# A change to a kernel

A Trainium2 kernel in Tile. Each change is traced through the code before it is run; then its result is given, and at the end why.

## The inputs

From the reference program:

~~~python
D_MODEL = 1024
BATCH = 1
SEQ = 1024
DEPTH = 2
HEAD_DIM = 64
A_WIDTH = D_MODEL // 2
A_HEADS = A_WIDTH // HEAD_DIM
CHUNK = 128
B_WIDTH = D_MODEL // 2
CONV_WIDTH = 31
IN_WIDTH = 2 * A_WIDTH + 2 * B_WIDTH
ATTN_HEADS = D_MODEL // HEAD_DIM
DILATED_PATTERNS = ((128, 1), (512, 4), (2048, 16))
BLOCK = 128
ROPE_THETA = 10000.0
D_FF = 2816
FFN_CONV_WIDTH = 3
EPS = 1e-6
NEG = -1e30
kernel_name = 'hybrid_gmlp_conformer_dilated_attn_block'
_drawn_inputs = setup_inputs
def setup_inputs(seed: int = 0) -> dict:
    key = jax.random.key(seed)
    keys = iter(jax.random.split(key, 32))
    n_even = (DEPTH + 1) // 2
    n_odd = DEPTH // 2
    f32 = jnp.float32
    def nrm(shape, scale):
        return jax.random.normal(next(keys), shape, f32) * scale
    def gain(shape):
        return 1.0 + nrm(shape, 0.02)
    return {
        'x': nrm((BATCH, SEQ, D_MODEL), 1.0),
        'even_norm_g': gain((n_even, D_MODEL)),
        'even_w_in': nrm((n_even, D_MODEL, IN_WIDTH), D_MODEL ** -0.5),
        'even_b_in': nrm((n_even, IN_WIDTH), 0.02),
        'even_v_ln_g': gain((n_even, A_WIDTH)),
        'even_v_ln_b': nrm((n_even, A_WIDTH), 0.02),
        'even_w_s': nrm((n_even, A_HEADS, CHUNK, CHUNK), CHUNK ** -0.5),
        'even_b_s': gain((n_even, A_HEADS, CHUNK)),
        'even_conv_w': nrm((n_even, CONV_WIDTH, B_WIDTH), CONV_WIDTH ** -0.5),
        'even_conv_b': nrm((n_even, B_WIDTH), 0.02),
        'even_conv_ln_g': gain((n_even, B_WIDTH)),
        'even_conv_ln_b': nrm((n_even, B_WIDTH), 0.02),
        'even_w_out': nrm((n_even, A_WIDTH + B_WIDTH, D_MODEL), (A_WIDTH + B_WIDTH) ** -0.5),
        'odd_norm_g': gain((n_odd, D_MODEL)),
        'odd_w_qkv': nrm((n_odd, D_MODEL, 3 * D_MODEL), D_MODEL ** -0.5),
        'odd_w_o': nrm((n_odd, D_MODEL, D_MODEL), D_MODEL ** -0.5),
        'ffn_norm_g': gain((DEPTH, D_MODEL)),
        'ffn_w_up': nrm((DEPTH, D_MODEL, 2 * D_FF), D_MODEL ** -0.5),
        'ffn_conv_w': nrm((DEPTH, FFN_CONV_WIDTH, 2 * D_FF), FFN_CONV_WIDTH ** -0.5),
        'ffn_conv_b': nrm((DEPTH, 2 * D_FF), 0.02),
        'ffn_w_down': nrm((DEPTH, D_FF, D_MODEL), D_FF ** -0.5),
        'final_norm_g': gain((D_MODEL,)),
    }
def setup_inputs(seed=0):
    import zlib
    import numpy as np
    out = dict(_drawn_inputs(seed))
    spreads = {}
    factors = {'even_norm_g': 3.247,
     'even_b_in': 3.333,
     'even_v_ln_g': 8.0,
     'even_v_ln_b': 8.0,
     'even_b_s': 6.438,
     'even_conv_b': 3.103,
     'even_conv_ln_g': 5.223,
     'even_conv_ln_b': 6.072,
     'odd_norm_g': 8.0,
     'ffn_norm_g': 3.229,
     'ffn_conv_b': 3.214,
     'final_norm_g': 2.74}
    for name, (base, spread) in spreads.items():
        noise = np.random.default_rng([zlib.crc32(name.encode()), seed]).standard_normal(out[name].shape)
        drawn = base * np.exp(spread * noise) if base else spread * noise
        out[name] = jnp.asarray(drawn.astype(out[name].dtype))
    for name, factor in factors.items():
        out[name] = (out[name] * factor).astype(out[name].dtype)
    return out
~~~

## The kernel

This version passes the check below. Parts that the changes do not touch are left out, as marked.

~~~python
from collections import deque
from contextlib import ExitStack
import numpy as np
import concourse.bass as bass
import concourse.tile as tile
from concourse import mybir
from concourse.masks import make_identity
from concourse._compat import with_exitstack
F32 = mybir.dt.float32
F32R = mybir.dt.float32r
AF = mybir.ActivationFunctionType
ALU = mybir.AluOpType
P = 128
D = 1024
S = 1024
NT = S // P
KT = D // P
HALF = 512
DEPTH = 2
AW = 512
# ... lines 21 to 34 stand in the diff
V_LAG = 11
MIX_LAG = 8
# ... lines 37 to 43 stand in the diff
D_TAIL = 4
LEADS = (4, 6)
START_AT = 8
class Ticker:
    def __init__(self):
        self.t = 0
        self.due = {}
        self.hooks = []
    def after(self, n, fn, late=0):
        self.due.setdefault(self.t + n, []).append((late, len(self.due), fn))
    def tick(self, n=1):
        for _ in range(n):
            self.t += 1
            for _, _, fn in sorted(self.due.pop(self.t, []), key=lambda e: e[0]):
                fn()
            for h in self.hooks:
                h()
    def until(self, cond):
        guard = 0
        while not cond():
            self.tick()
            guard += 1
            assert guard < 10000
    def drain(self):
        while self.due:
            self.tick()
class Meter:
    def __init__(self, eng, fixed, per_elem):
        self.eng, self.fixed, self.per_elem = eng, fixed, per_elem
        self.backlog = 0.0
    def __getattr__(self, name):
        fn = getattr(self.eng, name)
        def call(*args, **kw):
            dst = kw["out"] if "out" in kw else args[name == "bn_stats"]
            n = 1
            for d in dst.shape[1:]:
                n *= d
            self.backlog += self.fixed + self.per_elem * n
            return fn(*args, **kw)
        return call
    def step(self, us):
        self.backlog = max(0.0, self.backlog - us)
@with_exitstack
def block_kernel(ctx, tc, io, out):
    nc = tc.nc
    ctx.enter_context(tc.manual_schedule())
    tk = Ticker()
    vec = Meter(nc.vector, 0.12, 1.06e-3)
    pool = Meter(nc.gpsimd, 0.12, 2.25e-3)
    tk.hooks.append(lambda: (vec.step(1.28), pool.step(1.3)))
    after, tick = tk.after, tk.tick
    cpool = ctx.enter_context(tc.tile_pool(name="cpool", bufs=1))
    smpool = ctx.enter_context(tc.tile_pool(name="smpool", bufs=6))
    hpool = ctx.enter_context(tc.tile_pool(name="hpool", bufs=H_TILES))
    spool = ctx.enter_context(tc.tile_pool(name="spool", bufs=S_TILES))
    pspool = ctx.enter_context(
        tc.tile_pool(name="pspool", bufs=8, space=bass.MemoryType.PSUM))
    dpool = ctx.enter_context(
        tc.tile_pool(name="dpool", bufs=1, space=bass.MemoryType.DRAM))
    uid = [0]
    def nm(base):
        uid[0] += 1
        return f"{base}_{uid[0]}"
    def stile(shape=(P, D), dt=F32, name="s"):
        return spool.tile(list(shape), dt, tag="s", name=nm(name))
    def bank(name="ps"):
        return pspool.tile([P, HALF], F32, tag="ps", name=nm(name))
    def htile(shape=(P, 2, D), dt=F32R, name="h"):
        return hpool.tile(list(shape), dt, tag="h", name=nm(name))
    def hpair(shape, name):
        t = htile([P, 2, int(np.prod(shape[1:]))], name=name)
        if len(shape) == 2:
            return t[:, 0, :], t[:, 1, :]
        a, b = shape[1:]
        return tuple(t[:, z, :].rearrange("p (a b) -> p a b", a=a, b=b) for z in range(2))
    ident = cpool.tile([P, P], F32, tag="ident", name="ident")
    make_identity(nc, ident)
    mhalf = cpool.tile([P, 4], F32, tag="mhalf", name="mhalf")
    nc.gpsimd.memset(mhalf, -0.5)
    def param(key, shape, l=None):
        t = cpool.tile(list(shape), F32, tag=key, name=nm(key))
        nc.sync.dma_start(t, io[key] if l is None else io[key][l])
# ... lines 126 to 131 left out
        (eng or vec).tensor_tensor(lo, src, f32v(hi), op=ALU.subtract)
# ... lines 133 to 135 left out
    class Weights:
        def __init__(self, groups):
# ... lines 138 to 141 left out
            self.raws = deque()
            self.parts = deque()
            self.lo_eng = None
        def fetch(self):
            if self.nf < len(self.items):
# ... lines 147 to 149 left out
                self.raws.append(raw)
        def split_next(self, now=False):
# ... lines 152 to 155 left out
            raw = self.raws.popleft()
# ... lines 157 to 165 left out
            self.parts.append((hi, lo))
        def take(self, spread, delay=0):
            n = self.sizes[self.gi]
            self.gi += 1
            while len(self.parts) < n:
                self.split_next(True)
            ws = [self.parts.popleft() for _ in range(n)]
            if self.gi < len(self.sizes):
                left = self.sizes[self.gi] - len(self.parts)
                for i in range(left):
# ... lines 176 to 185 left out
    def inv_sqrt_newton(sm, v, y0, t, y):
# ... lines 187 to 192 left out
        vec.tensor_scalar(sm[:, t], sm[:, t], -0.5, 1.5, op0=ALU.mult, op1=ALU.add)
# ... lines 194 to 203 left out
    class Normed:
# ... lines 205 to 217 left out
        def wait(self, t):
            tk.until(lambda: self.done[t] == 4)
            return self.at(t)
        def wait_tile(self, i):
            tk.until(lambda: self.done[i // 4] > i % 4)
            return self.at(i // 4)
    def rms_start(x_t):
# ... lines 225 to 227 left out
        def mean():
            vec.tensor_scalar(sm[:, 1:2], sm[:, 0:1], 1.0 / D, EPS,
                              op0=ALU.mult, op1=ALU.add)
# ... lines 231 to 234 left out
    def rms_scale(xn, sm, x_t, gb, on_pool):
        if on_pool:
            nc.scalar.activation(xn, x_t, AF.Copy, scale=sm[:, 4:5])
# ... lines 238 to 241 left out
    def norm_tile(i, x_t, gb, hT, on_pool, start=False):
# ... lines 243 to 249 left out
        def d():
            st["ps"] = []
            for b in range(2):
# ... lines 253 to 256 left out
                st["ps"].append(ps)
        def e():
            c0 = (i % 4) * P
            src = st["ps"]
            if hT.raw is not None:
                hT.raw[i] = r = stile([P, 2, HALF], name="xr")
                for b, ps in enumerate(src):
                    nc.scalar.copy(r[:, b, :], ps)
                src = [r[:, b, :] for b in range(2)]
            for b, ps in enumerate(src):
                hh, hl = hT.block(i // 4, b)
                v = ps.rearrange("p (k t) -> p k t", k=4)
                split(v, hh[:, :, c0:c0 + P], hl[:, :, c0:c0 + P])
            hT.done[i // 4] += 1
        if start:
            after(1, a, 3)
            after(2, lambda: st["mean"](), 1)
            after(3, c)
            after(3, d)
            after(4, e, 2)
            return
        after(1, a)
        after(2, lambda: st["mean"]())
        after(3, c)
        after(4 + extra, d)
        after(5 + extra, e)
    def first_half(hT, ws, outs):
        for q in range(2):
            x = hT.wait_tile(2 * q + 1)
            cs = slice(q * 256, q * 256 + 256)
            for n, (wh, wl) in enumerate(ws):
                whv = wh.rearrange("p (k c) -> p k c", k=KT)
                wlv = wl.rearrange("p (k c) -> p k c", k=KT)
                if q == 0:
                    outs[(n, 0)] = bank("psu")
                for k in range(KT):
                    mm3(outs[(n, 0)][:, cs], (whv[:, k, :], wlv[:, k, :]),
                        x(k, cs), k == 0, k == KT - 1)
                    if k % 4 == 3:
                        yield
    def up_units(hT, ws, outs, done=None, early=False):
        if early:
            yield from first_half(hT, ws, outs)
            for n in range(len(ws)):
                after(1, lambda n=n: done(n, 0))
        for t in range(1 if early else 0, 2):
            x = hT.wait(t)
            for n, (wh, wl) in enumerate(ws):
                whv = wh.rearrange("p (k c) -> p k c", k=KT)
                wlv = wl.rearrange("p (k c) -> p k c", k=KT)
                ps = bank("psu")
                outs[(n, t)] = ps
                for k in range(KT):
                    mm3(ps, (whv[:, k, :], wlv[:, k, :]), x(k), k == 0, k == KT - 1)
                    if k == KT - 1 and done is not None:
                        after(1, lambda n=n, t=t: done(n, t))
                    if k % 2 == 1:
                        yield
    def drive(gen):
        for _ in gen:
            tick()
    def down_units(acts, ws, xs, then=None, to=None):
        to = to or xs
        n = len(ws)
        for i in range(NT):
            for t in range(2):
                sl = slice(t * HALF, (t + 1) * HALF)
                ps = bank("psd")
                for j in range(n):
                    ah, al = acts[j]
                    mm3(ps, (ah(i), al(i)), (ws[j][0][:, sl], ws[j][1][:, sl]),
                        j == 0, j == n - 1)
                    if j % 2 == 1 and j < n - 1:
                        yield
                after(1, lambda i=i, sl=sl, ps=ps: vec.tensor_tensor(
                    to[i][:, sl], ps, xs[i][:, sl], op=ALU.add))
                yield
            if then is not None:
                after(1, lambda i=i: then(i))
    def down_group(*args, **kw):
        drive(down_units(*args, **kw))
# ... lines 338 to 388 stand in the diff
            def done(n, t, c=c, outs=outs, st=st):
                if n != 1:
                    return
                sl = slice(t * HALF, (t + 1) * HALF)
                if t == 0:
                    st["sig"], st["h"] = stile(name="sig"), stile(name="h")
                nc.scalar.activation(st["sig"][:, sl], outs[(1, t)], AF.Sigmoid,
                                     bias=b_in[:, 12 + c:13 + c])
                vec.scalar_tensor_tensor(
                    st["h"][:, sl], outs[(0, t)], b_in[:, 8 + c:9 + c], st["sig"][:, sl],
                    op0=ALU.add, op1=ALU.mult)
                if t == 1:
                    queue_conv(c, st["h"])
            drive(up_units(hT, weights.take(3, 0 if c else W_DELAY), outs, done, c == 0))
        vgb = stile([P, 2, AW], name="vgb")
        vbi = stile([P, 2, AW], name="vbi")
        for r in range(2):
            nc.sync.dma_start(vgb[:, r, :], io["vln"][r:r + 1, :].partition_broadcast(P))
        nc.sync.dma_start(vbi[:, 0, :], io["b_v"][0:1, :].partition_broadcast(P))
        vhs = [(stile([P, NT, P], F32R, name="vh"), stile([P, NT, P], F32R, name="vl"))
               for _ in range(NC4)]
        v_done = [0]
        v_tmp = [None]
        def v_chain(i, ps):
            if i % 2 == 0:
                v_tmp[0] = stile([P, 2, AW], name="vn")
            sm = smpool.tile([P, 16], F32, tag="sm2", name=nm("sm2"), bufs=3)
            z = y = v_tmp[0][:, i % 2, :]
            def a():
                vec.tensor_tensor(z, ps, vbi[:, 0, :], op=ALU.add)
                nc.scalar.activation(z, z, AF.Gelu_apprx_tanh)
            def b():
                vec.bn_stats(sm[:, 0:6], z)
                vec.bn_aggr(sm[:, 6:8], sm[:, 0:6])
                vec.tensor_scalar_add(sm[:, 8:9], sm[:, 7:8], EPS)
                inv_sqrt_seed(sm, col(8), col(9))
            def c():
                inv_sqrt_newton(sm, col(8), col(9), col(10), col(11))
                vec.tensor_scalar(y, z, sm[:, 6:7], sm[:, 11:12],
                                        op0=ALU.subtract, op1=ALU.mult)
                pool.tensor_tensor(y, y, vgb[:, 0, :], op=ALU.mult)
                pool.tensor_tensor(y, y, vgb[:, 1, :], op=ALU.add)
            def d():
                for p4 in range(NC4):
                    hi_of(vhs[p4][0][:, i, :], y[:, p4 * P:(p4 + 1) * P])
                for p4 in range(NC4):
                    lo_of(vhs[p4][1][:, i, :], y[:, p4 * P:(p4 + 1) * P], vhs[p4][0][:, i, :])
                v_done[0] += 1
            after(1, a)
            after(2, b)
            after(4, c, -1)
            after(V_LAG, d)
# ... lines 441 to 447 stand in the diff
            ps = bank("psv")
            for k in range(KT):
                wh, wl = ws[k // 2]
                sl = slice((k % 2) * AW, (k % 2 + 1) * AW)
                mm3(ps, x(k, cs), (wh[:, sl], wl[:, sl]), k == 0, k == KT - 1)
                if k % 2 == 1:
# ... lines 454 to 460 stand in the diff
            out=wsT_r, in_=wsT_r, compare_op=ALU.is_ge, fill=0.0, base=0,
            pattern=[[0, A_HEADS], [1, P]], channel_multiplier=-1)
        wsh = stile([P, A_HEADS, P], F32R, name="wsh")
        wsl = stile([P, A_HEADS, P], F32R, name="wsl")
        after(4, lambda: split(wsT_r, wsh, wsl))
        us = {}
        yas = {}
        def mix_pair(c):
            st = {}
            def a():
                vh, vl = vhs[c]
                st["ps"] = []
                for e in range(2):
                    hh = 2 * c + e
                    ps = bank("psm")
                    ch = slice(e * HD, (e + 1) * HD)
                    mm3(ps, (wsh[:, hh, :], wsl[:, hh, :]), (vh[:, :, ch], vl[:, :, ch]),
                        True, True)
                    st["ps"].append(ps)
            def b():
                st["mixed"] = mixed = stile([P, NT, P], name="mixed")
                for e in range(2):
                    hh = 2 * c + e
                    nc.scalar.activation(
                        mixed[:, :, e * HD:(e + 1) * HD],
                        st["ps"][e].rearrange("p (c d) -> p c d", d=HD),
                        AF.Identity, bias=bs[:, hh:hh + 1])
            def d():
                st["pt"] = []
                for t in range(2):
                    pt = bank("pst")
                    for i in range(4):
                        nc.tensor.transpose(pt[:, i * P:(i + 1) * P],
                                            st["mixed"][:, 4 * t + i, :], ident)
                    st["pt"].append(pt)
            def e():
                u = us[c]
                for t in range(2):
                    sl = slice(t * HALF, (t + 1) * HALF)
                    vec.tensor_tensor(u[:, sl], st["pt"][t], u[:, sl], op=ALU.mult)
                yh, yl = hpair([P, S], "ya")
                split(u, yh, yl)
                yas[c] = tok_view(yh, yl)
            after(MIX_LAG + 1, a)
            after(MIX_LAG + 2, b)
            after(MIX_LAG + 4, d)
            after(MIX_LAG + 5, e)
        for c in range(NC4):
            outs = {}
            def done(n, t, c=c, outs=outs):
                if t == 0:
                    us[c] = stile(name="u")
                sl = slice(t * HALF, (t + 1) * HALF)
                nc.scalar.activation(us[c][:, sl], outs[(0, t)], AF.Gelu_apprx_tanh,
                                     bias=b_in[:, c:c + 1])
                if t == 1:
                    mix_pair(c)
            drive(up_units(hT, weights.take(2), outs, done))
        weights.lo_eng = None
        ybs = {}
        def yb_chain(t):
            yns = [None] * 4
            sm = smpool.tile([P, 48], F32, tag="sm4", name=nm("sm4"), bufs=1)
            st = {"ps": []}
            def turn(q):
                i = 4 * t + q
                ps = bank("psc")
                for c in range(NC4):
                    nc.tensor.transpose(ps[:, c * P:(c + 1) * P],
                                        accs[c][:, i * P:(i + 1) * P], ident)
                st["ps"].append(ps)
            def stats(q):
                vec.bn_stats(sm[:, 6 * q:6 * q + 6], st["ps"][q])
                vec.bn_aggr(sm[:, 24 + 2 * q:26 + 2 * q], sm[:, 6 * q:6 * q + 6])
            def inv():
                var = sm[:, 24:32].rearrange("p (q e) -> p q e", e=2)[:, :, 1]
                vec.tensor_scalar_add(sm[:, 32:36], var, EPS)
                inv_sqrt_seed(sm, slice(32, 36), slice(36, 40))
            def root():
                inv_sqrt_newton(sm, slice(32, 36), slice(36, 40), slice(40, 44), slice(44, 48))
                mean = sm[:, 24:32].rearrange("p (q e) -> p q e", e=2)[:, :, 0]
                vec.scalar_tensor_tensor(sm[:, 32:36], mean, -1.0, sm[:, 44:48],
                                         op0=ALU.mult, op1=ALU.mult)
            def rows(q):
                if q % 2 == 0:
                    st["yn"] = stile([P, 2, AW], name="yn")
                yns[q] = yn = st["yn"][:, q % 2, :]
                nc.scalar.activation(yn, st["ps"][q], AF.Identity,
                                     bias=sm[:, 32 + q:33 + q], scale=sm[:, 44 + q:45 + q])
            def back(cp):
                yb = stile([P, 2, HALF], name="yb")
                pbs = []
                for e in range(2):
                    c = 2 * cp + e
                    pb = bank("psb")
                    for q in range(4):
                        nc.tensor.transpose(pb[:, q * P:(q + 1) * P],
                                            yns[q][:, c * P:(c + 1) * P], ident)
                    pbs.append(pb)
                def act():
                    for e in range(2):
                        c = 2 * cp + e
                        nc.scalar.activation(yb[:, e, :], pbs[e], AF.Silu,
                                             bias=clnb[:, c:c + 1], scale=clng[:, c:c + 1])
                def spl():
                    yh = stile([P, 2, HALF], F32R, name="ybh")
                    yl = stile([P, 2, HALF], F32R, name="ybl")
                    split(yb, yh, yl)
                    ybs[(t, cp)] = (yh, yl)
                after(1, act)
                after(2, spl)
            for q in range(4):
                after(1 + q // 2, lambda q=q: turn(q))
                after(2 + q // 2, lambda q=q: stats(q), 1)
            after(4, inv)
            after(5, root)
            for q in range(4):
                after(6 + q // 2, lambda q=q: rows(q))
# ... lines 579 to 585 stand in the diff
                started.append(tk.t)
                yb_chain(0)
                after(4, lambda: yb_chain(1))
        tk.hooks.append(yb_hook)
        xb = [htile([P, 2, D], F32, "x") for _ in range(2)]
        xs = [xb[i // 2][:, i % 2, :] for i in range(4)] + [stile(name="x") for _ in range(4)]
        for i in range(NT):
            nc.sync.dma_start(xs[i], x_src[i * P:(i + 1) * P, :])
        for ks in ((0, 1), (2, 3)):
            tk.until(lambda: all(k in yas for k in ks))
            down_group([yas[k] for k in ks], weights.take(4), xs)
        tk.until(lambda: len(ybs) == 4)
        tk.hooks.remove(background)
        tk.hooks.remove(yb_hook)
        def yb_view(c):
            def pick(part):
                return lambda i: ybs[(i // 4, c // 2)][part][
                    :, c % 2, (i % 4) * P:(i % 4 + 1) * P]
            return pick(0), pick(1)
        late()
        down_group([yb_view(k) for k in range(NC4)], weights.take(4), xs, then(xs))
    def act_dram(l):
        return dpool.tile([NPAIR, P, S], F32, tag=f"act{l}", name=f"act{l}")
    def ffn_up(l, acts):
        fcw = param("fcw", [P, 2 * NPAIR, 3], l)
        fcb = param("fcb", [P, 2 * NPAIR], l)
        raws = {}
        first = []
        def fetch(j):
            if j < NPAIR:
                raws[j] = (stile(name="wr"), stile(name="wr"))
                for n in range(2):
                    src = io["w_up"][l, j + n * NPAIR].rearrange("p k c -> p (k c)")
                    nc.sync.dma_start(raws[j][n], src)
        def base(y, c, m, sl):
            nc.scalar.activation(y[:, sl], c, AF.Identity, bias=fcb[:, m:m + 1],
                                 scale=fcw[:, m, 2:3])
        def taps(y, c, before, m, sl):
            for tap in (1, 0):
                s = 2 - tap
                w = fcw[:, m, tap:tap + 1]
                o = sl.start
                if before is not None:
                    vec.scalar_tensor_tensor(
                        y[:, o:o + s], before[:, HALF - s:], w, y[:, o:o + s],
                        op0=ALU.mult, op1=ALU.add)
                vec.scalar_tensor_tensor(
                    y[:, o + s:o + HALF], c[:, :HALF - s], w, y[:, o + s:o + HALF],
                    op0=ALU.mult, op1=ALU.add)
        halves = (slice(0, HALF), slice(HALF, S))
        class Conv:
            def __init__(self, j):
                self.j, self.y, self.c, self.n = j, {}, {}, 0
            def put(self, n, t, c):
                if n not in self.y:
                    self.y[n] = stile(name="y")
                m = self.j + n * NPAIR
                self.c[(n, t)] = c
                base(self.y[n], c, m, halves[t])
                taps(self.y[n], c, self.c.get((n, 0)) if t else None, m, halves[t])
                self.n += 1
                if n == 0 and t == 1:
                    after(3, lambda: nc.scalar.activation(self.y[0], self.y[0], AF.Silu))
                if self.n == 4:
                    after(6, self.gate)
            def gate(self):
                vec.tensor_tensor(self.y[1], self.y[0], self.y[1], op=ALU.mult)
                after(1, lambda: nc.sync.dma_start(acts[self.j], self.y[1]))
        def view(part):
            return part.rearrange("p (k c) -> p k c", k=4)
        def start():
            fetch(0)
            def part():
                hi, lo = stile(dt=F32R, name="wh"), stile(dt=F32R, name="wl")
                raw = raws[0][len(first)]
                hi_of(hi, raw)
                after(1, lambda hi=hi, lo=lo, raw=raw: lo_of(lo, raw, hi))
                first.append((hi, lo))
            after(START_AT, part)
            after(START_AT + 2, part)
            after(START_AT + 4, lambda: fetch(1))
        def plain(hT):
            tk.until(lambda: len(first) == 2 and 1 in raws)
# ... lines 669 to 676 left out
        def plan(j, lead, lag=0):
# ... lines 678 to 685 left out
            def sums():
# ... lines 687 to 689 left out
                pool.tensor_tensor(s12[:, 0, :], v[:, 0, :], v[:, 1, :], op=ALU.add)
# ... lines 691 to 720 left out
        tails = deque()
# ... lines 722 to 736 left out
        class Pair:
            def __init__(self, j, hT):
                self.hT, self.o, self.cv, self.sn = hT, prep[j], Conv(j), {}
            def part(self, key, e):
                return self.o[key][0][:, e, :], self.o[key][1][:, e, :]
            def snap(self, key):
                self.sn[key] = stile([P, HALF], name="sn")
                nc.scalar.copy(self.sn[key], self.b)
            def p12(self, late=0):
# ... lines 746 to 749 left out
                def c11():
                    vec.tensor_tensor(self.a, self.a, self.sn["p1"], op=ALU.add)
# ... lines 752 to 756 left out
            def p57(self):
# ... lines 758 to 761 left out
                def c22():
                    self.e = bank("pse")
                    vec.tensor_tensor(self.e, self.c, self.sn["u3"], op=ALU.add)
                    self.sn["e"] = self.e
                after(2, c22)
            def p4(self):
                tk.until(lambda: "u3" in self.sn)
# ... lines 769 to 771 left out
            def p3(self):
                tk.until(lambda: "e" in self.sn and "s4" in self.o)
                hl = self.o["s4"]
                product(self.c, (hl[:, 0, :], hl[:, 1, :]), self.hT.block(1, 1), False, True)
                def c12():
                    vec.tensor_tensor(self.c, self.c, self.sn["u2"], op=ALU.add)
                    after(1, lambda: self.cv.put(0, 1, self.c))
                after(1, c12)
        def run(hT):
# ... lines 781 to 806 left out
            tails.extend((two.p4, two.p3))
            for j in range(3, NPAIR):
# ... lines 809 to 814 left out
                while tails:
                    tails.popleft()()
                p.p6()
                p.p57()
                tails.extend((p.p4, p.p3))
            return tails
        return start, run
    def ffn_down(l, acts, x_src, tails, then, late):
# ... lines 823 to 846 left out
        todo_f, todo_p = deque(steps), deque(steps)
        def ahead(n_f, n_p, done):
            while todo_f and len(steps) - len(todo_f) < done + n_f:
                fetch(*todo_f.popleft())
            while todo_p and len(steps) - len(todo_p) < done + n_p:
                part(*todo_p.popleft())
# ... lines 853 to 861 left out
        def finish(p, i, banks):
            t = 4 * p + i
            for h in range(2):
                sl = slice(h * HALF, (h + 1) * HALF)
                vec.tensor_tensor(xs[t][:, sl], banks[h], xs[t][:, sl], op=ALU.add)
# ... lines 867 to 870 left out
        while tails:
            tails.popleft()()
        done = 0
        for p in range(2):
# ... lines 875 to 882 left out
            for k, i in order:
                if k > seen:
# ... lines 885 to 892 left out
                    tk.until(lambda: (p, k) in w_op)
# ... lines 894 to 901 left out
    def attention(x_dram, hT, then, late):
        o_dram = dpool.tile([KT, P, S], F32, tag="o_dram", name="o_dram")
        l_dram = dpool.tile([KT, 16, P], F32, tag="l_dram", name="l_dram")
# ... lines 905 to 917 left out
        def lazy(name):
            box = []
            def get():
                if not box:
                    box.append(stile(name=name))
                return box[0]
            return get
        def rotate(raw, fin):
# ... lines 926 to 936 left out
            def add():
                vec.tensor_tensor(raw(), raw(), st["sw"], op=ALU.add)
# ... lines 939 to 947 left out
            after(8, add)
# ... lines 949 to 956 left out
        def prepare(hp):
            sets[hp] = {}
            def fin_k(kh, kl):
                k2 = [(hpair([P, S], "k") if e or hp % 2 else (stile(dt=F32R, name="k"), stile(dt=F32R, name="k")))
# ... lines 961 to 991 left out
        def scores(hp, e, qi, p):
# ... lines 993 to 1000 left out
            for a, w in ((0, min(n, cut)), (cut, n - cut)):
# ... lines 1002 to 1007 left out
                pss.append((a, w, ps))
            def top():
                for a, w, ps in pss:
                    vec.tensor_tensor_reduce(
                        out=p[:, a:a + w], in0=ps[:, :w],
                        in1=mask[:, S - n + a:S - n + a + w],
                        op0=ALU.add, op1=ALU.max, scale=1.0,
# ... lines 1015 to 1018 left out
            def ex():
                c = e * 8 + qi
                nc.scalar.activation(p, p, AF.Exp, bias=sm[:, 2:3], scale=0.125,
# ... lines 1022 to 1033 left out
        for (hp, e, j), gi in first.items():
            s_at.setdefault(gi - LEAD, []).append((hp, e, j, 0))
            s_at.setdefault(gi - LEAD + 1, []).append((hp, e, j, 1))
        ptiles = {}
        def do_scores(hp, e, j, odd):
            n0, n1 = P * (2 * j + 1), P * (2 * j + 2)
            if not odd:
                if n0 + n1 <= S:
# ... lines 1042 to 1070 left out
        def value(hp, e, j, g):
# ... lines 1072 to 1085 left out
            if j in (2, 1) and g == j:
# ... lines 1087 to 1089 left out
                def ev():
                    vec.tensor_tensor(o, po[HD:P, :], o, op=ALU.add)
# ... lines 1092 to 1124 left out
        def o_split(hp, o):
            oh, ol = hpair([P, S], "o")
# ... lines 1127 to 1137 left out
        def all_units():
# ... lines 1139 to 1148 left out
            for i in range(NT):
                xs.append(xb[i // 2][:, i % 2, :] if i < 4 else stile(name="x"))
                after(1, lambda i=i: nc.sync.dma_start(xs[i], x_dram[i * P:(i + 1) * P, :]))
            while any(k not in o_acts for k in O_GROUPS[0]):
# ... lines 1153 to 1157 left out
        def feed(n):
            state["want"] += n
            while state["done"] < state["want"] and not state["end"]:
# ... lines 1161 to 1165 left out
        while state["done"] < n_units * AHEAD:
            feed(1)
            tick()
        tk.until(lambda: "v" in sets[0])
# ... lines 1170 to 1175 left out
        for gi, step in enumerate(steps):
            hp = step[0]
            for a in s_at.get(gi, ()):
                tk.until(lambda: "q" in sets[a[0]])
# ... lines 1180 to 1195 left out
        while not state["end"]:
# ... lines 1197 to 1199 left out
        for n, ks in enumerate(O_GROUPS[1:]):
            tk.until(lambda: all(k in o_acts for k in ks))
            if ks is O_GROUPS[-1]:
                late()
            down_group([o_acts[k] for k in ks], weights.take(4), xs if n == 0 else xn,
                       then(xn) if ks is O_GROUPS[-1] else None, to=xn)
# ... lines 1206 to 1208 left out
    def mix_groups():
        w_in = [io["w_in"][m].rearrange("p k c -> p (k c)") for m in range(16)]
        g = [[w_in[8 + c], w_in[12 + c]] for c in range(NC4)]
        g += [[io["w_v"][k] for k in range(4)]]
        g += [[w_in[c]] for c in range(NC4)]
# ... lines 1214 to 1222 left out
    x_drams = {ph: dpool.tile([S, D], F32, tag=f"x_{ph}", name=f"x_{ph}")
# ... lines 1224 to 1233 left out
    def final(xs):
        gb = load_gain(4)
        def f(i):
# ... lines 1237 to 1243 left out
            def mean():
                vec.tensor_scalar(sm[:, 6:7], sm[:, 0:1], 1.0 / D, EPS,
                                  op0=ALU.mult, op1=ALU.add)
                vec.scalar_tensor_tensor(sm[:, 1:2], sm[:, 5:6], 1.0 / D, sm[:, 6:7],
                                         op0=ALU.mult, op1=ALU.add)
# ... lines 1249 to 1262 left out
    for i in range(NT):
        xt = stile(name="x0")
        nc.sync.dma_start(xt, io["x"][i * P:(i + 1) * P, :])
        xs.append(xt)
# ... lines 1267 to 1272 left out
    cw = param("cw", [P, NC4, CONV_W])
    cb = param("cb", [P, NC4])
    clng = param("clng", [P, NC4])
    clnb = param("clnb", [P, NC4])
# ... lines 1277 to 1282 left out
    tk.until(lambda: hT.done[0] >= 2 and len(weights.parts) == 2)
# ... lines 1284 to 1311 left out
    tk.drain()
def shape_constants():
    d = np.arange(P)[:, None] + (S - P) - np.arange(S)[None, :]
# ... lines 1315 to 1319 left out
    ang = np.arange(S, dtype=np.float32)[None, :] * inv[:, None]
# ... lines 1321 to 1325 left out
def layout(i):
# ... lines 1327 to 1335 left out
    a = {
# ... lines 1337 to 1346 left out
        "cw": i["even_conv_w"][0].reshape(CONV_W, NC4, P).transpose(2, 1, 0),
# ... lines 1348 to 1359 left out
def kernel(**inputs):
# ... lines 1361 to 1371 left out
    out = nc.dram_tensor("out_0_dram", (S, D), F32, kind="ExternalOutput").ap()
# ... lines 1373 to 1375 left out
    return r.results[0]["out_0_dram"].reshape(1, S, D)
~~~

## The check

Each version is built for the chip and then run in the instruction-level simulator with its race detector on. The run must end, and the outputs must be finite and agree with the reference within bounds. A version can fail by a data race, a semaphore race, a deadlock, NaN or inf, wrong values, a read of memory that it has not written, or a refusal by the build. The simulator fills memory that was never written with NaN and refuses most reads of bytes that still belong to an earlier tile. Tile gives a tile its slot at its first write; tiles of one tag take their slots in the order in which the code first writes them, while other ready work may be reordered; a deadlock over slots is found when the kernel is built. The race detector takes semaphore waits and drains, with what follows from them, as order. Queue order serves between TensorE's matmuls and transposes, except in the row-tile case below; on another engine it does not order a compute instruction's write after an earlier compute instruction's read, whatever the distance. It also counts as data races, when nothing orders them, two engines on one PSUM bank and 32-partition quadrant, reads included; two matmuls from different row tiles of one tiling mode into one bank and quadrant; and two Pool instructions in which different Q7 cores both read or both write the same 16 partitions, the cores being counted from each operand's start partition. A wait on an engine's compute instruction covers its earlier compute instructions. Most reads of SBUF or PSUM bytes last written under another tensor's name are refused, padding included.

## Change 1, to the kernel above

~~~diff
--- before.py
+++ after.py
@@ -21,14 +21,15 @@
 NC4 = AW // P
 A_HEADS = 8
 CONV_W = 31
-POOL_TAPS = (0, 10, 11, 19)
 HD = 64
 D_FF = 2816
 NPAIR = D_FF // P
 EPS = 1e-6
 NEG = -1e30
 O_GROUPS = ((0, 1, 2), (3, 4), (5, 6, 7))
-OWN_ACC = (2, 3)
+DMA_TAPS = (0, 13, 14, 15)
+DMA_PACE = 2
+DMA_STEPS = 5
 NORM_POOL = 6
 N_EXTRA = 4
 N_EXTRA2 = 2
@@ -37,7 +38,7 @@
 W_AT = 6
 W_DELAY = 6
 U_AHEAD = 16
-V_SLACK = [1.0, 0]
+V_SLACK = 1.0
 LAST_RATE = 0.6
 H_TILES = 14
 S_TILES = 23
@@ -338,51 +339,54 @@
     def tok_view(hi, lo):
         return (lambda i: hi[:, i * P:(i + 1) * P], lambda i: lo[:, i * P:(i + 1) * P])
     def mix(x_src, hT, then, late):
-        accs, pool_todo, conv_todo = [], deque(), deque()
-        counts = {}
-        slack = [1.1, 1.5]
+        accs, conv_todo = [], deque()
+        dma_todo, dma_last = {}, {}
+        left = [0]
+        slack = [1.1]
         def queue_conv(c, h):
             acc = stile(name="acc")
             accs.append(acc)
+            side = stile(name="side") if DMA_TAPS[c] else None
             nc.scalar.activation(acc, h, AF.Identity, bias=cb[:, c:c + 1],
                                  scale=cw[:, c, CONV_W - 1:CONV_W])
-            n = POOL_TAPS[c]
-            counts[c] = n
-            own = c in OWN_ACC
-            side = []
-            def pool_tap(j):
+            taps = list(range(CONV_W - 2, -1, -1))
+            n = DMA_TAPS[c]
+            left[0] += n
+            def dma_tap(j):
                 s = CONV_W - 1 - j
-                if own and not side:
-                    side.append(stile(name="side"))
-                    pool.memset(side[0][:, :s], 0.0)
-                    nc.scalar.activation(side[0][:, s:], h[:, :S - s], AF.Copy,
+                if len(dma_todo[c]) == n - 1:
+                    pool.memset(side[:, :s], 0.0)
+                    nc.scalar.activation(side[:, s:], h[:, :S - s], AF.Copy,
                                          scale=cw[:, c, j:j + 1])
-                else:
-                    to = side[0] if own else acc
-                    t = stile(name="tap")
-                    nc.scalar.activation(t, h, AF.Copy, scale=cw[:, c, j:j + 1])
-                    pool.tensor_tensor(to[:, s:], t[:, :S - s], to[:, s:], op=ALU.add)
-                counts[c] -= 1
+                    left[0] -= 1
+                    return
+                t = stile(name="tap")
+                nc.scalar.activation(t, h, AF.Copy, scale=cw[:, c, j:j + 1])
+                def add():
+                    nc.gpsimd.dma_start(side[:, s:], t[:, :S - s], accum_op=ALU.add)
+                    left[0] -= 1
+                    if not dma_todo[c]:
+                        after(DMA_STEPS, lambda: conv_todo.append(lambda: vec.tensor_tensor(
+                            acc, side, acc, op=ALU.add)))
+                        after(DMA_STEPS, lambda: left.__setitem__(0, left[0] - 1))
+                after(1, add)
             def dve_tap(j):
                 s = CONV_W - 1 - j
                 vec.scalar_tensor_tensor(
                     acc[:, s:], h[:, :S - s], cw[:, c, j:j + 1], acc[:, s:],
                     op0=ALU.mult, op1=ALU.add)
-            def ready():
-                return counts[c] == 0
-            taps = list(range(CONV_W - 2, -1, -1))
-            for j in taps[:n]:
-                pool_todo.append(lambda j=j: pool_tap(j))
-            for j in taps[n:]:
-                conv_todo.append(((lambda: True) if own else ready, lambda j=j: dve_tap(j)))
-            if own:
-                conv_todo.append((ready, lambda: vec.tensor_tensor(
-                    acc, side[0], acc, op=ALU.add)))
+            left[0] += n > 0
+            dma_todo[c] = deque(lambda j=j: dma_tap(j) for j in taps[:n])
+            dma_last[c] = tk.t
+            conv_todo.extend(lambda j=j: dve_tap(j) for j in taps[n:])
         def background():
-            while pool_todo and pool.backlog < slack[1]:
-                pool_todo.popleft()()
-            while conv_todo and vec.backlog < slack[0] and conv_todo[0][0]():
-                conv_todo.popleft()[1]()
+            ready = [c for c in dma_todo if dma_todo[c] and tk.t >= dma_last[c] + DMA_STEPS]
+            if ready and tk.t >= max(dma_last.values()) + DMA_PACE:
+                c = min(ready, key=lambda c: (dma_last[c], c))
+                dma_last[c] = tk.t
+                dma_todo[c].popleft()()
+            while conv_todo and vec.backlog < slack[0]:
+                conv_todo.popleft()()
         tk.hooks.append(background)
         for c in range(NC4):
             outs, st = {}, {}
@@ -441,7 +445,7 @@
         weights.lo_eng = pool
         ws = weights.take(3)
         after(U_AHEAD, weights.split_next)
-        slack[:] = V_SLACK
+        slack[0] = V_SLACK
         for i in range(NT):
             x = hT.wait(i // 4)
             cs = slice((i % 4) * P, (i % 4 + 1) * P)
@@ -454,7 +458,7 @@
                     if k == KT - 1:
                         v_chain(i, ps)
                     tick()
-        slack[:] = [1.1, 1.5]
+        slack[0] = 1.1
         wsT_r = stile([P, A_HEADS, P], name="wsr")
         nc.sync.dma_start(wsT_r, io["w_sT"])
         nc.gpsimd.affine_select(
@@ -579,7 +583,7 @@
             after(8, lambda: back(0))
             after(9, lambda: back(1))
         def conv_finished():
-            return not pool_todo and not conv_todo
+            return not left[0] and not conv_todo
         started = []
         def yb_hook():
             if not started and conv_finished():
~~~

### Trace

1. The diff, hunk by hunk.
- Constants: `POOL_TAPS` and `OWN_ACC` go; `DMA_TAPS = (0, 13, 14, 15)`, `DMA_PACE = 2`, `DMA_STEPS = 5` come.
- `V_SLACK` becomes the scalar 1.0.
- `queue_conv`: `side` (tag "s") is made for c = 1, 2, 3. `pool_tap` becomes `dma_tap`, which adds a "tap" tile into `side` with an accumulating GpSimd DMA. The final `acc += side` is queued by `after(DMA_STEPS, ...)`. The counter `left` replaces `counts`. `background` paces the DMA taps.
- `slack[0] = V_SLACK` and `slack[0] = 1.1` around the v loop.
- `conv_finished` tests `left[0]`.
No PSUM bank or explicit semaphore is touched.

2. Is `accum_op` legal on this DMA? `nc.gpsimd.dma_start(side[:, s:], t[:, :S - s], accum_op=ALU.add)` is issued from GpSimd. The Trainium skill, "DMA: Bandwidth & Descriptors", states that per-element accumulate is available only on the software path issued from GpSimd. Both sides are SBUF, F32, 128 partitions, with a contiguous last dim. Each destination element is named once. For s = 2 the shapes are [128, 1022] on both sides; for c = 3, s = 15, they are [128, 1009]. Offsets are multiples of 4 bytes. The engine and memories are the permitted ones.

3. Which branch does each trip take? `dma_todo[c].popleft()()` pops before the call. For c = 1, n = 13, the first call sees length 12 = n − 1 and takes the first branch with j = 29, s = 1: `pool.memset(side[:, :1], 0.0)` and an activation into `side[:, 1:]` from `h[:, :1023]`. Together they write all 1024 columns under the name `side`. The second call sees 11 and takes the DMA branch with j = 28, s = 2. The last sees 0 with j = 17, s = 13. `t` is written whole by `activation(t, h, ...)` before the DMA reads `t[:, :S - s]`. No unwritten byte is read. For c = 0, n = 0: `side` is None, the deque is empty, and `ready` never holds 0.

4. Are all 31 taps counted once? The tap j = 30 seeds `acc` with the bias. `taps[:n]` go to `side` and `taps[n:]` to `dve_tap`. For c = 1 that is 29..17 and 16..0; for c = 2, 29..16 and 15..0; for c = 3, 29..15 and 14..0. The shift matches `dve_tap`: `side[:, s:] += cw[j] * h[:, :S - s]`. The sums equal the old ones up to fp32 ordering.

5. Does the final add fire exactly once, after the last DMA? The test `if not dma_todo[c]` runs inside `add`, one tick after its pop. The next pop for the same c needs `tk.t >= dma_last[c] + 5`. For the next-to-last tap, popped at T, `add` runs at T+1 with one item still queued, and the last pop comes at T+5 or later. Only the last `add` sees an empty deque. `vec.tensor_tensor(acc, side, acc)` is then traced five ticks after the last DMA, once for each chunk.

6. Does `left` reach zero only at the end? For c = 1: +13, +1 from `n > 0`, so 14. Decrements: one in the first branch, 12 in `add`, one delayed, also 14. For c = 2 it is 15 and for c = 3 it is 16, both balanced. The two `after(DMA_STEPS, ...)` callbacks fall on the same tick with `late=0`, and the stable sort keeps the append first. The hooks run afterwards, `background` before `yb_hook`. `conv_finished` is therefore false until the final add has been popped, and `yb_chain` transposes `accs[c]` only after that add in code order.

7. Can two accumulating DMAs on one `side` overlap? The same skill page warns that nothing holds the bytes between an accumulate's read and write, and that a shared queue does not order two DMAs. The later one has to wait on the earlier one's completion. Tile derives waits from each tile's access history: both DMAs name `side` as destination over overlapping columns (2..1023, then 3..1023). That is a write-after-write pair in code order, and it gets a semaphore wait. The first DMA likewise overlaps the activation's write to `side[:, 1:]`. The memset's column 0 is read only by the final VectorE add, a cross-engine read-after-write. The five-tick spacing is pacing; the order comes from the tile dependency.

8. Pool neighbours. The memset covers 128 partitions from partition 0, as do the `pool.tensor_tensor` calls of `v_chain`, so each core keeps its own 16 partitions. Removing the `ready` gate removes no hardware wait: it kept DVE taps off `acc` while Pool added into it, and no tap of the side path touches `acc` now.

9. Does `background` keep running until the taps end? With three chunks each ready every 5 ticks and a global pace of 2, the rate is at most one tap per 2 ticks. There are 42 taps. A `queue_conv` call also sets `dma_last[c]` and delays the others by up to 2 ticks. The chunks are queued roughly 16 ticks apart, at about 16, 32, 48 and 64. c = 1 runs 13 taps at 5 to 6 ticks, ending near tick 105; c = 3 ends near 64 + 15·6 = 154. `tk.until(lambda: len(ybs) == 4)` ticks until the hook has fired, so the trace terminates.

10. Can tag "s" with 23 slots run out in a cycle? Old code: `side` for c = 2, 3, with DVE taps of c = 1 gated behind Pool taps. New code: one more `side` (c = 1), first written near tick 37. Its final add joins the back of `conv_todo`, behind up to 30 + 17 + 16 + 15 = 78 DVE taps at about 1.2 backlog each, against a drain of 1.28 per tick. During the v loop the printed tiles are 4 `acc`, up to 3 `h`, 3 `side`, 1 to 2 `tap`, `vgb`, `vbi`, 8 `vh`/`vl` and 1 to 2 `vn`. That gives 22 to 24 if all are live together. The `vhs` take slots at first write, 11 ticks after the first `v_chain`, near tick 79. `h` of c = 0 is gone by then. `wsr`, `wsh` and `wsl` arrive after tick 96, when `vn`, `vgb` and `vbi` are about to be released and c = 1 is finishing. The old code also lowered the Pool slack to 0 in the v loop, holding `h` tiles through it. The tiles used by `Weights` and `Normed` are in lines left out, so the total cannot be formed. A slot wait on a `tap` resolves when an earlier DMA ends, and that DMA depends only on earlier code. The printed lines show tight pressure and no definite cycle.

11. Weighing. Legality, coverage, indices and counters close on printed lines. The riskiest new access is the chain of accumulating DMAs into `side[:, s:]`, ordered by the dependency on the destination of `nc.gpsimd.dma_start(side[:, s:], ...)` and spaced by `tk.t >= dma_last[c] + DMA_STEPS`. The open risk is a slot deadlock on tag "s" from the third `side` and its long life; it is possible, not shown. The version is expected to pass.

Verdict before the run: it passes the check (chance of passing: 62 in 100).

### Result

The version deadlocked.

~~~text
DeadlockException: Deadlock detected!
Tile vl_128_927 (needed by I-1088, InstTensorTensor from kernel.py::83) is waiting for a slot of tag 's' of pool 'spool' (bufs=23); all of that tag's slots are held by acc_117_911, acc_72_484, acc_83_615, acc_97_756, h_109_836, h_80_552, h_92_687, side_118_912, side_84_616, side_98_757, vbi_120_916, vgb_119_915, vh_121_920, vh_123_922, vh_125_924, vh_127_926, vl_122_921, vl_124_923, vl_126_925, vn_133_964, vn_141_1056, wr_113_866, wr_131_945.
If the tiles on a line above must be live at the same time, raise bufs= for their tag or give some of them another tag.
  line 1377, in kernel: with tile.TileContext(nc) as tc:
~~~

## Trying a fix

Slots of tag "s" run out in `d` of `v_chain`. The `vl_128` write needs a 24th slot. The 23 holders are four `acc`, three `h`, three `side`, `vgb`, `vbi`, four `vh`, three `vl`, two `vn` and two `wr`. Step 10 counted 22 to 24 but left the two `wr` out. Every `h` and `side` is held by taps and a final add traced after this write, and the DMA taps among them need `tap` tiles first written after it, so none can be released first. The change set this off: it adds a `side` for c = 1 and lets 13 paced taps hold that chunk's `h` into the v loop. Later `tap`, `wsr`, `wsh`, `wsl` and `us` need room too, so one slot is too little. Accumulating the DMA taps into `acc`, which is already live and fully written, removes all three `side` tiles.

~~~diff
--- before.py
+++ after.py
@@ -347,5 +347,4 @@
             acc = stile(name="acc")
             accs.append(acc)
-            side = stile(name="side") if DMA_TAPS[c] else None
             nc.scalar.activation(acc, h, AF.Identity, bias=cb[:, c:c + 1],
                                  scale=cw[:, c, CONV_W - 1:CONV_W])
@@ -355,19 +354,9 @@
             def dma_tap(j):
                 s = CONV_W - 1 - j
-                if len(dma_todo[c]) == n - 1:
-                    pool.memset(side[:, :s], 0.0)
-                    nc.scalar.activation(side[:, s:], h[:, :S - s], AF.Copy,
-                                         scale=cw[:, c, j:j + 1])
-                    left[0] -= 1
-                    return
                 t = stile(name="tap")
                 nc.scalar.activation(t, h, AF.Copy, scale=cw[:, c, j:j + 1])
                 def add():
-                    nc.gpsimd.dma_start(side[:, s:], t[:, :S - s], accum_op=ALU.add)
+                    nc.gpsimd.dma_start(acc[:, s:], t[:, :S - s], accum_op=ALU.add)
                     left[0] -= 1
-                    if not dma_todo[c]:
-                        after(DMA_STEPS, lambda: conv_todo.append(lambda: vec.tensor_tensor(
-                            acc, side, acc, op=ALU.add)))
-                        after(DMA_STEPS, lambda: left.__setitem__(0, left[0] - 1))
                 after(1, add)
             def dve_tap(j):
@@ -376,5 +365,4 @@
                     acc[:, s:], h[:, :S - s], cw[:, c, j:j + 1], acc[:, s:],
                     op0=ALU.mult, op1=ALU.add)
-            left[0] += n > 0
             dma_todo[c] = deque(lambda j=j: dma_tap(j) for j in taps[:n])
             dma_last[c] = tk.t
~~~

At the failing write the count falls from 24 to 21, or 22 with a `tap`. Counting on through `wsr`, `wsh`, `wsl` and the `us` tiles gives about 22 with all three `h` kept. `left` now balances with one decrement per DMA. DMA and VectorE taps share `acc`, so Tile must order every overlapping pair. The left-out weight fetches could still add a slot, and the accumulating DMA has not yet been run; a pass is more likely than not. Chance of passing: 74 in 100.

The patched version passed the check.

The pass confirms that the shortage of "s" slots is cured; the forecast's later count of about 22 was not measured, a single added slot was not tried, so that it is too little is inferred, and the patched version was not run on a chip. DMA taps remain, but the separate partial sum is given up: DMA and VectorE taps of a chunk now wait on each other at `acc`. The memset start and the final add go, so each of the 42 taps is a DMA.

## Why change 1 failed

A tile takes its slot at its first write and gives it up only after its last use, read or write, and the tiles of one tag are first written in code order. When every slot is held, a write therefore has to find a holder whose last use needs neither that write nor a later first write of the tag. Here every later DMA tap needs a `tap` tile whose first write comes after that of `vl_128`, so it cannot be moved ahead.

Before the change, `OWN_ACC = (2, 3)` gave only two chunks a `side`, made at the first Pool tap, and the Pool taps of c = 1 went into `acc`. The 0 in `V_SLACK` also kept `background` from starting Pool taps during the v loop. The build stops while the instructions are being ordered, so no program exists and nothing reaches a chip.

The trace in hindsight. Step 10 reached "22 to 24" against 23 slots, then closed on "tight pressure and no definite cycle" without fixing the count at the deciding moment, the first `d()` of `v_chain`.

By the trace's own ticks that moment is near 79, and c = 1 ends near 105, so the `h` and `side` of c = 1 are still live there. The tiles in printed lines already make 22, which left one slot for `tap` and the weight tiles. The weight tiles are made in lines left out, but the message names two `wr` tiles among the holders at that moment.

The step also reasoned about a slot wait on a `tap`, whereas the tile that waits is a `vl`, and no DMA already traced frees a slot for it. Step 11 named the slot deadlock as the open risk and still expected a pass. Step 5 was also wrong that the final add is traced five ticks after the last DMA: it is only queued then, and `background` traces it after the taps ahead of it in `conv_todo`, as step 10 has it, so a `side` can live longer than step 5 allows.

To carry over. When a change adds a long-lived tile to a shared tag or lengthens a tile's life, count the holders at the first writes of that tag, above all where a batch of tiles takes them, and check that a slot is free or that some holder's last use needs neither that write nor a later first write of the tag and, under `tc.manual_schedule()`, is not held behind that write by the written order of the engines. A count that reaches `bufs` with prefetch tiles still uncounted points to a slot deadlock unless there is such a holder.
